# A change to a kernel

A Trainium2 kernel in Tile. Each change is traced through the code before it is run; then its result is given, and at the end why.

## The inputs

From the reference program:

~~~python
D_MODEL = 2048
BATCH = 1
SEQ = 256
DEPTH = 1
PLE_DIM = 256
EPS = 1e-6
SSM_WIDTH = D_MODEL // 2
SSM_GROUP = 16
SSM_GROUPS = SSM_WIDTH // SSM_GROUP
SSM_STATE = 64
DT_MIN = 1e-3
DT_MAX = 1e-1
N_HEADS = 8
N_KV_HEADS = 2
HEAD_DIM = 128
ATTN_WIDTH = N_HEADS * HEAD_DIM
Q_LORA_RANK = 512
IDX_HEADS = 16
IDX_DIM = 64
TOPK_MAX = 256
Q_BLOCK = 128
IN_SIZES = (SSM_WIDTH, SSM_WIDTH, Q_LORA_RANK, N_KV_HEADS * HEAD_DIM, N_KV_HEADS * HEAD_DIM,
            ATTN_WIDTH, IDX_DIM, IDX_HEADS, D_MODEL, D_MODEL)
IN_WIDTH = sum(IN_SIZES)
kernel_name = "hybrid_s5_dsa_gated_block"
~~~

The reference program's inputs, by name, type and shape:

~~~text
x: float32 [1, 256, 2048]
p: float32 [1, 1, 256, 256]
g_mix: float32 [1, 2048]
w_in: float32 [1, 2048, 8272]
g_q: float32 [1, 512]
w_uq: float32 [1, 512, 1024]
w_uq_idx: float32 [1, 512, 1024]
g_kidx: float32 [1, 64]
a_re: float32 [1, 64, 64]
a_im: float32 [1, 64, 64]
log_dt: float32 [1, 64]
b_re: float32 [1, 64, 64, 16]
b_im: float32 [1, 64, 64, 16]
c_re: float32 [1, 64, 16, 64]
c_im: float32 [1, 64, 16, 64]
d_skip: float32 [1, 1024]
w_glu: float32 [1, 1024, 2048]
w_ssm_out: float32 [1, 1024, 2048]
w_attn_out: float32 [1, 1024, 2048]
w_o: float32 [1, 2048, 2048]
g_ple: float32 [1, 2048]
w_ple_gate: float32 [1, 2048, 2048]
w_ple: float32 [1, 256, 2048]
g_ple_post: float32 [1, 2048]
g_final: float32 [2048]
~~~

## The kernel

This version passes the check below.

~~~python
import math
from contextlib import ExitStack
import concourse.bass as bass
import concourse.tile as tile
from concourse import mybir
from concourse.masks import make_identity
from concourse._compat import with_exitstack
F32 = mybir.dt.float32
F32R = mybir.dt.float32r
I32 = mybir.dt.int32
AF = mybir.ActivationFunctionType
ALU = mybir.AluOpType
AX = mybir.AxisListType
PSUM = bass.MemoryType.PSUM
DRAM = bass.MemoryType.DRAM
P = 128
T = 256
D = 2048
KT = 16
EPS = 1e-6
FILL = -3.0e38
MARK = -3.4028234663852886e38
NEG = -1.0e30
MAGIC = 12582912.0
VW = 336
GA1 = 3
NC = 4
CW = 512
OFF = 16
NWARM = 30
BUDGET = 1.3
TRLAG = 2
LASTU = 8
C_U, C_ZS, C_CQ, C_K, C_V, C_ZA, C_KI, C_GS, C_GA = 0, 1024, 2048, 2560, 2816, 3072, 4096, 4176, 6224
G_MIX, G_Q, G_PLE, G_DSK, G_KIDX = 0, 16, 20, 36, 44
N_GAIN = 45
@with_exitstack
def block_kernel(ctx: ExitStack, tc: tile.TileContext, A: dict, out: bass.AP):
    nc = tc.nc
    V, S, G, PE = nc.vector, nc.scalar, nc.gpsimd, nc.tensor
    TT, STT = nc.vector.tensor_tensor, nc.vector.scalar_tensor_tensor
    cp = ctx.enter_context(tc.tile_pool(name="cp", bufs=1))
    wp = ctx.enter_context(tc.tile_pool(name="wp", bufs=4))
    ev = ctx.enter_context(tc.tile_pool(name="ev", bufs=2))
    dp = ctx.enter_context(tc.tile_pool(name="dp", bufs=1, space=DRAM))
    pm = ctx.enter_context(tc.tile_pool(name="pm", bufs=3, space=PSUM))
    pa = ctx.enter_context(tc.tile_pool(name="pa", bufs=2, space=PSUM))
    psm = ctx.enter_context(tc.tile_pool(name="psm", bufs=1, space=PSUM))
    uid = [0]
    def nm(s):
        uid[0] += 1
        return f"{s}_{uid[0]}"
    def slot(tag, shape, dt=F32):
        return cp.tile(shape, dt, tag=tag, name=nm(tag))
    def const(s, shape, dt=F32):
        return cp.tile(shape, dt, tag=s, name=s)
    def etmp(tag, shape=(P, T), dt=F32, bufs=2):
        return ev.tile(list(shape), dt, tag=tag, name=nm(tag), bufs=bufs)
    def main_ps():
        return pm.tile([P, 512], F32, tag="main", name=nm("main"))
    def aux_ps():
        return pa.tile([P, 2, 512], F32, tag="aux", name=nm("aux"))
    def small_ps():
        return psm.tile([P, 512], F32, tag="small", name=nm("small"))
    NCH = A["wts"].shape[0]
    raws = {}
    dma_next = [0]
    chunks = []
    def issue_unit(between=None):
        n = dma_next[0]
        if n >= len(units):
            return
        c, h, cols = units[n][:3]
        kind, idx = chunks[c]
        r = wp.tile([P, 1024], F32, tag="raw", name=nm("raw"), bufs=5)
        src = (A["wts"][idx] if kind == "w" else A["wvk"][idx])[:, h * cols:(h + 1) * cols]
        q = 2 if between else 1
        for i in range(q):
            s = slice(i * cols // q, (i + 1) * cols // q)
            nc.sync.dma_start(r[:, s], src[:, s])
            if between and i == 0:
                between()
        raws[n] = r
        dma_next[0] += 1
    warm = cp.tile([P, T], mybir.dt.bfloat16, tag="rowA", name="warm")
    V.memset(warm, 0.0)
    wps = main_ps()
    gains = const("gains", [P, N_GAIN])
    xT = slot("S1", [P, KT, T])
    sabc = const("sabc", [P, 3, 32])
    def first_loads():
        def xload(q, k, n):
            q.dma_start(xT[:, k:k + n, :], A["xT"][:, k:k + n, :])
        nc.scalar.dma_start(gains, A["gains"])
        xload(nc.scalar, 0, 2)
        issue_unit(lambda: xload(nc.sync, 2, 2))
        xload(nc.sync, 4, 4)
        issue_unit()
        xload(nc.sync, 8, 4)
        xload(nc.sync, 12, 4)
        for i in range(3):
            issue_unit()
        nc.sync.dma_start(sabc, A["sabc"])
    def gcol(base, i, p0=0, p1=P):
        return gains[p0:p1, base + i:base + i + 1]
    ident = const("ident", [P, P])
    make_identity(nc, ident)
    ones = const("ones", [P, 2])
    V.memset(ones, 1.0)
    mhalf = const("mhalf", [P, 2])
    V.memset(mhalf, -0.5)
    first = const("first", [P, 2])
    def mm(o, l, r, start=True, stop=True, **kw):
        PE.matmul(o, l, r, start=start, stop=stop, **kw)
    def mm3(o, wh, wl, ah, al, start, stop):
        mm(o, wh, ah, start=start, stop=False)
        mm(o, wh, al, start=False, stop=False)
        mm(o, wl, ah, start=False, stop=stop)
    def transpose(o, i, idn):
        PE.matmul(o, i, idn, is_transpose=True)
    def rstd_cols(sq, n, denom, tag, more=None):
        v = (ev if tag == "rcq" else cp).tile([P, 2], F32, tag=tag + "_v", name=tag + "_v", bufs=1)
        if more is None:
            ps = small_ps()
            for t in range(2):
                mm(ps[:, 2 * t:2 * t + 2], sq[:n, t * P:(t + 1) * P], ones[:n, :])
            ss = ps[:, 0:4:2]
        else:
            ps = aux_ps()
            for m in (sq, more):
                for t in range(2):
                    mm(ps[:, t, 0:2], m[:n, t * P:(t + 1) * P], ones[:n, :], start=m is sq, stop=m is more)
            ss = ps[:, :, 0]
        V.tensor_scalar(v, ss, 1.0 / denom, EPS, ALU.mult, ALU.add)
        col = (ev if tag == "rcq" else cp).tile([P, 2], F32, tag=tag + "_c", name=tag + "_c", bufs=1)
        G.tensor_tensor(col, v, mhalf, ALU.pow)
        return col
    slots = {"row1": "rowA", "rowcq": "rowB"}
    def row_gen(sq, denom, tag, row):
        yield ("lag", 1)
        col = rstd_cols(sq, P, denom, tag)
        yield ("lag", 1)
        R[row] = row_of(col, row)
    def row_of(col, tag):
        ps = small_ps()
        for t in range(2):
            mm(ps[:, t * P:(t + 1) * P], col[:, t:t + 1].to_broadcast([P, P]), ident)
        row = cp.tile([P, T], F32, tag=slots[tag], name=tag)
        S.copy(row, ps[:, :T])
        return row
    units = []
    deferred = []
    step = [0]
    def defer(n, fn):
        deferred.append((step[0] + n, fn))
    def run_deferred(flush=False):
        while True:
            due = [d for d in deferred if flush or d[0] <= step[0]]
            if not due:
                return
            for d in due:
                deferred.remove(d)
            for d in due:
                d[1]()
    threads = []
    credit = [0.0]
    def spawn(gen, lag=0):
        t = [gen, step[0] + lag, False]
        threads.append(t)
        return t
    def spawn_first(gen):
        t = spawn(gen)
        threads.insert(0, threads.pop())
        return t
    def advance(t):
        try:
            r = next(t[0])
        except StopIteration:
            t[2] = True
            threads.remove(t)
            return 0.0
        if isinstance(r, tuple):
            t[1] = step[0] + r[1]
            return 0.0
        return r
    def pump(budget):
        credit[0] = min(credit[0] + budget, 3.0)
        while credit[0] > 0:
            ready = [t for t in threads if t[1] <= step[0]]
            if not ready:
                return
            credit[0] -= advance(ready[0])
    def drain(t):
        while not t[2]:
            advance(t)
    his, los = {}, {}
    R = {}
    def unit_tile(tag, u):
        j = u - (len(units) - LASTU)
        if 0 <= j < LASTU - 4:
            if j == 0:
                R[tag + "x"] = slot("S2" if tag == "hi" else "S3", [P, LASTU - 4, 1024], F32R)
            return R[tag + "x"][:, j, :]
        return wp.tile([P, 1024], F32R, tag=tag, name=nm(tag))
    def unit_hi(u):
        if u >= len(units):
            return
        cols = units[u][2]
        hi = unit_tile("hi", u)
        src = raws[u][:, :cols]
        q = 2 if u < 3 else 1
        for i in range(q):
            o = slice(i * cols // q, (i + 1) * cols // q)
            S.copy(hi[:, o], src[:, o])
        his[u] = hi
    def unit_lo(u):
        if u >= len(units):
            return
        cols = units[u][2]
        lo = unit_tile("lo", u)
        src = raws.pop(u)
        q = 2 if u < 3 else 1
        for i in range(q):
            o = slice(i * cols // q, (i + 1) * cols // q)
            TT(lo[:, o], src[:, o], his[u][:, o].bitcast(F32), ALU.subtract)
        los[u] = lo
    def add_chunk(u0, u1, cols=1024, idx=None):
        c = len(chunks)
        if idx is None:
            n = sum(1 for k in chunks if k[0] == "w")
            chunks.append(("w", n))
        else:
            chunks.append(("v", idx))
        units.append((c, 0, cols) + u0)
        units.append((c, 1, cols) + u1)
    def flush():
        run_deferred(True)
    def block_k16(act, evac, need=None, need1=None, M=P, acc=None, late=1, split=False):
        st = {}
        def go(h, hi, lo):
            ah, al = act()
            if h == 0:
                st["ps"] = (acc or main_ps)()
            ps = st["ps"]
            if split:
                for i, (w, a) in enumerate(((hi, ah), (lo, ah), (hi, al))):
                    for k in range(8):
                        kt = 8 * h + k
                        mm(ps[:M, :T], w[:, k * M:(k + 1) * M], a[:, kt, :], start=kt == 0 and i == 0,
                           stop=kt == 15 and i == 2)
            for k in range(0 if split else 8):
                kt = 8 * h + k
                mm3(ps[:M, :T], hi[:, k * M:(k + 1) * M], lo[:, k * M:(k + 1) * M], ah[:, kt, :], al[:, kt, :],
                    kt == 0, kt == 15)
            if h == 1:
                defer(late, lambda: evac(ps))
        return (lambda hi, lo: go(0, hi, lo), need), (lambda hi, lo: go(1, hi, lo), need1)
    def weave():
        units[-3], units[-2] = units[-2], units[-3]
    def block_tm(act, kts, evac, needs=None, aux=False):
        st = {}
        n = kts // 2
        def go(i, hi, lo):
            ah, al = act()
            if i == 0 and aux:
                ps = aux_ps()
                st["ps"] = [ps[:, 0, :], ps[:, 1, :]]
            elif i == 0:
                st["ps"] = [main_ps(), None]
            for h in range(2):
                if st["ps"][h] is None:
                    st["ps"][h] = main_ps()
                ps = st["ps"][h]
                hs = slice(h * P, (h + 1) * P)
                for k in range(2):
                    kt = 2 * i + k
                    w = slice(k * CW, (k + 1) * CW)
                    mm(ps, ah[:, kt, hs], hi[:, w], start=kt == 0, stop=False)
                    mm(ps, ah[:, kt, hs], lo[:, w], start=False, stop=False)
                    mm(ps, al[:, kt, hs], hi[:, w], start=False, stop=kt == kts - 1)
                if i == n - 1:
                    defer(h, lambda h=h, ps=ps: evac(h, ps))
        return [(lambda hi, lo, i=i: go(i, hi, lo), (needs or {}).get(i)) for i in range(n)]
    def add_tm(us):
        if len(us) == 1:
            us = us + [None]
        for a, b in zip(us[::2], us[1::2]):
            add_chunk(a, b)
    def block_small(act, kts, nblk, evacs, need=None):
        def go(hi, lo):
            ah, al = act()
            for b in range(nblk):
                ps = main_ps()
                for kt in range(kts):
                    o = (b * kts + kt) * P
                    mm3(ps[:, :T], hi[:, o:o + P], lo[:, o:o + P], ah[:, kt, :], al[:, kt, :], kt == 0, kt == kts - 1)
                defer(1, lambda ps=ps, e=evacs[b]: e(ps))
        return (go, need)
    def hilo(ap):
        return ap[:, 0], ap[:, 1]
    zs_d = dp.tile([8, P, T], F32, tag="zs_d", name="zs_d")
    za_d = dp.tile([8, P, T], F32, tag="za_d", name="za_d")
    gs_d = dp.tile([NC, 2, P, CW], F32, tag="gs_d", name="gs_d")
    ga_d = dp.tile([NC, 2, P, CW], F32, tag="ga_d", name="ga_d")
    def big_slot(tag, off=0):
        t = slot(tag, [P, KT * T + OFF], F32R)
        return t[:, off:off + KT * T].rearrange("p (k t) -> p k t", t=T)
    xgh = big_slot("XH")
    for t in ("sp_dt", "sp_mag", "sp_x"):
        const(t, [P, 32])
    for t in ("re_v", "re_c"):
        const(t, [P, 2])
    xgl = big_slot("XL")
    xsq = slot("S2", [P, KT, T])
    def xhi(ks):
        for k in ks:
            S.activation(xgh[:, k, :], xT[:, k, :], AF.Copy, scale=gcol(G_MIX, k))
    def xlo(ks):
        for k in ks:
            STT(xgl[:, k, :], xT[:, k, :], gcol(G_MIX, k), xgh[:, k, :].bitcast(F32), ALU.mult, ALU.subtract)
    def xnorm_gen():
        for h in range(2):
            S.activation(xsq[:, 8 * h:8 * h + 8, :], xT[:, 8 * h:8 * h + 8, :], AF.Square)
            yield 0.0
            yield ("lag", 1)
        for n in (8, 4, 2, 1):
            TT(xsq[:, 0:n, :], xsq[:, 0:n, :], xsq[:, n:2 * n, :], ALU.add)
            yield 1.0
        yield ("lag", 1)
        R["col1"] = rstd_cols(xsq[:, 0, :], P, D, "r1")
        yield ("lag", 1)
        R["row1"] = row_of(R["col1"], "row1")
    def xact():
        return xgh, xgl
    u = slot("S5", [P, 8, T])
    def ev_u(nb):
        def f(ps):
            drain(R["xnorm"])
            TT(u[:, nb, :].rearrange("p (r j m) -> p r j m", r=2, j=4),
               ps[:, :T].rearrange("p (m j r) -> p r j m", j=4, r=2),
               R["row1"].rearrange("p (m j r) -> p r j m", j=4, r=2), ALU.mult)
            if nb == 7:
                R["s5"] = spawn(s5_gen(), 1)
        return f
    ua = {}
    def first_acc(nb):
        def f():
            if nb == 0:
                ua["ps"] = aux_ps()
            return ua["ps"][:, nb, :]
        return f
    for nb in range(8):
        add_chunk(*block_k16(xact, ev_u(nb), acc=first_acc(nb) if nb < 2 else None,
                             late=(6, 5, 3, 2)[nb] if nb < 4 else 1, split=nb < 2))
        if nb == 1:
            weave()
    def ev_act(fn, dst, nb):
        def f(ps):
            t = etmp("t", bufs=9)
            TT(t, ps[:, :T], R["row1"], ALU.mult)
            def g():
                s = etmp("big", (P, CW), bufs=4)[:, :T]
                S.activation(s, t, fn)
                nc.scalar.dma_start(dst[nb], s)
            defer(1, g)
        return f
    def ev_gate(dst, nb):
        def f(h, ps):
            s = etmp("big", (P, CW), bufs=4)
            S.activation(s, ps, AF.Sigmoid, scale=R["col1"][:, h:h + 1])
            nc.scalar.dma_start(dst[nb, h], s)
        return f
    def ev_cq(nb):
        def f(ps):
            if nb == 0:
                R["cq"] = slot("S6", [P, 2, 4, T], F32R)
                R["cqacc"] = etmp("acc", bufs=1)
            t = etmp("t", bufs=9)
            TT(t, ps[:, :T], R["row1"], ALU.mult)
            hl = R["cq"]
            s = R["cqacc"] if nb == 0 else etmp("t", bufs=9)
            def a():
                S.activation(hl[:, 0, nb, :], t, AF.Copy, scale=gcol(G_Q, nb))
                S.activation(s, t, AF.Square)
            def g():
                STT(hl[:, 1, nb, :], t, gcol(G_Q, nb), hl[:, 0, nb, :].bitcast(F32), ALU.mult, ALU.subtract)
                if nb:
                    TT(R["cqacc"], R["cqacc"], s, ALU.add)
                if nb == 3:
                    R["cqt"] = spawn_first(row_gen(R["cqacc"], 512, "rcq", "rowcq"))
            defer(1, a)
            defer(2, g)
        return f
    ki = const("ki", [P, T])
    wtok = const("wtok", [P, 2, 16])
    def ev_k(nb):
        def f(ps):
            if nb == 0:
                R["kv"] = slot("kb", [P, 2, 2, T])
            TT(R["kv"][:, 0, nb, :], ps[:, :T], R["row1"], ALU.mult)
        return f
    vst = {}
    def ki_gen():
        kis, ssq, var, rk, kin = vst["kis"], vst["ssq"], vst["var"], vst["rk"], vst["kin"]
        yield ("lag", 1)
        for t in range(2):
            S.activation(kin[:, t, :64], kis[:, t, :64], AF.Square, accum_out=ssq[:, t:t + 1])
        yield ("lag", 1)
        V.tensor_scalar(var, ssq, 1.0 / 64, EPS, ALU.mult, ALU.add)
        G.tensor_tensor(rk, var, mhalf, ALU.pow)
        V.tensor_scalar(wtok, kis[:, :, 64:80], 0.03125, None, ALU.mult)
        yield ("lag", 1)
        for t in range(2):
            for d in range(2):
                V.tensor_scalar(kin[:, t, 64 * d:64 * d + 64], kis[:, t, :64], rk[:, t:t + 1], None, ALU.mult)
        yield 0.6
        yield ("lag", 1)
        ps = small_ps()
        for t in range(2):
            transpose(ps[:, t * P:(t + 1) * P], kin[:, t, :], ident)
        S.activation(ki, ps[:, :T], AF.Copy, scale=gcol(G_KIDX, 0))
    def vunit(i):
        def go(hi, lo):
            if i == 0:
                vst["ps"] = [main_ps(), main_ps()]
            for k in range(2):
                kt = 2 * i + k
                w = slice(k * VW, (k + 1) * VW)
                for t in range(2):
                    ps = vst["ps"][t][:, :VW]
                    ts_ = slice(t * P, (t + 1) * P)
                    mm(ps, xgh[:, kt, ts_], hi[:, w], start=kt == 0, stop=False)
                    mm(ps, xgh[:, kt, ts_], lo[:, w], start=False, stop=False)
                    mm(ps, xgl[:, kt, ts_], hi[:, w], start=False, stop=kt == 15)
            if i == 7:
                def e():
                    vst["kis"] = etmp("kis", (P, 2, 80), bufs=1)
                    vst["kin"] = etmp("kin", (P, 2, P), bufs=1)
                    for n in ("ssq", "var", "rk"):
                        vst[n] = etmp("k" + n, (P, 2), bufs=1)
                    for t in range(2):
                        c1 = R["col1"][:, t:t + 1]
                        V.tensor_scalar(vst["kis"][:, t, :], vst["ps"][t][:, 256:VW], c1, None, ALU.mult)
                        S.activation(R["kv"][:, 1, t, :], vst["ps"][t][:, :256], AF.Copy, scale=c1)
                    R["kit"] = spawn_first(ki_gen())
                defer(1, e)
        return (go, None)
    def ev_q(i):
        def f(ps):
            if i == 0:
                drain(R["cqt"])
                R["qq"] = slot("S2", [P, 16, T])
            TT(R["qq"][:, i, :], ps[:, :T], R["rowcq"], ALU.mult)
            if i == 15:
                R["attn"] = spawn(attn_gen(), 1)
        return f
    def ev_glu(nb):
        st = {}
        def fb(ps):
            st["b"] = etmp("t", bufs=9)
            S.activation(st["b"], ps[:, :T], AF.Sigmoid)
            st["z"] = etmp("zld", bufs=2)
            nc.sync.dma_start(st["z"], zs_d[nb])
        def fa(ps):
            if nb == 0:
                R["ys"] = slot("S3", [P, 2, 8, T], F32R)
            hl = R["ys"]
            t = etmp("t", bufs=9)
            TT(t, ps[:, :T], st["b"], ALU.mult)
            y = etmp("t", bufs=9)
            TT(y, t, st["z"], ALU.mult)
            defer(1, lambda: S.copy(hl[:, 0, nb, :], y))
            defer(2, lambda: TT(hl[:, 1, nb, :], y, hl[:, 0, nb, :].bitcast(F32), ALU.subtract))
        return [fb, fa]
    def ccol(nb):
        return slice(nb * CW, (nb + 1) * CW)
    def gate_load(src, nb):
        for h in range(2):
            g = etmp("big", (P, CW), bufs=4)
            nc.sync.dma_start(g, src[nb, h])
            R.setdefault("gld", {})[nb, h] = g
    def ring():
        R["ring"] = slot("S4", [P, 4, CW])
        R["ri"] = 0
    def tmp():
        R["ri"] += 1
        return R["ring"][:, R["ri"] % 4, :]
    def ev_sso(nb):
        def f(h, ps):
            if nb == 0 and h == 0:
                R["os"] = slot("S1", [P, 2, D])
            g = R["gld"].pop((nb, h))
            TT(R["os"][:, h, ccol(nb)], ps, g, ALU.mult)
        return f
    def to_channels(src, nb, done):
        ps = aux_ps()
        for h in range(2):
            for b in range(4):
                o = (b % 2) * T + h * P
                transpose(ps[:, b // 2, o:o + P], src[:, h, nb * CW + b * P:nb * CW + (b + 1) * P], ident)
        done(ps.rearrange("p a (b t) -> p (a b) t", b=2))
    def ev_ao(nb):
        def tr(ps):
            r = slice(4 * nb, 4 * nb + 4)
            S.copy(R["mh"][:, r, :], ps)
            TT(R["ml"][:, r, :], ps, R["mh"][:, r, :].bitcast(F32), ALU.subtract)
        def f(h, ps):
            if nb == 0 and h == 0:
                R["mh"] = slot("S2", [P, KT, T], F32R)
                R["ml"] = slot("S3", [P, KT, T], F32R)
                ring()
            g = R["gld"].pop((nb, h))
            t = tmp()
            TT(t, ps, g, ALU.mult)
            o = R["os"][:, h, ccol(nb)]
            TT(o, t, o, ALU.add)
            if h == 1:
                defer(TRLAG, lambda: to_channels(R["os"], nb, tr))
        return f
    def ev_o(nb):
        def tr(ps):
            for b in range(4):
                k = 4 * nb + b
                S.activation(R["x2h"][:, k, :], ps[:, b, :], AF.Copy, scale=gcol(G_PLE, k))
            for b in range(4):
                k = 4 * nb + b
                STT(R["x2l"][:, k, :], ps[:, b, :], gcol(G_PLE, k), R["x2h"][:, k, :].bitcast(F32),
                    ALU.mult, ALU.subtract)
        def f(h, ps):
            if nb == 0 and h == 0:
                R["x2"] = slot("S1", [P, 2, D])
                R["x2h"] = big_slot("XH", OFF)
                R["x2l"] = big_slot("XL", OFF)
                R["sq2"] = const("sq2", [P, 2, NC])
            x2 = R["x2"][:, h, ccol(nb)]
            TT(x2, ps, R["gld"].pop((nb, h)), ALU.add)
            S.activation(tmp(), x2, AF.Square, accum_out=R["sq2"][:, h, nb:nb + 1])
            if h == 1:
                defer(TRLAG, lambda: to_channels(R["x2"], nb, tr))
                if nb == NC - 1:
                    defer(1, lambda: R.__setitem__("r2", rstd_tok(R["sq2"], D, "r2")))
        return f
    def rstd_tok(sq, denom, tag):
        tile = (lambda n: etmp(n, (P, 2), bufs=1)) if tag == "r2" else (lambda n: const(n, [P, 2]))
        v = tile(tag + "_v")
        V.tensor_reduce(v, sq, AX.X, ALU.add)
        V.tensor_scalar(v, v, 1.0 / denom, EPS, ALU.mult, ALU.add)
        c = tile(tag + "_c")
        G.tensor_tensor(c, v, mhalf, ALU.pow)
        return c
    def pg_part(ps, h, c, j, late=0, final=False):
        x2 = R["x2"][:, h, c]
        n = c.stop - c.start
        s = tmp()[:, :n]
        S.activation(s, ps[:, :n], AF.Sigmoid, scale=R["r2"][:, h:h + 1])
        def g():
            TT(s, s, R["e"][:, h, c], ALU.mult)
            TT(x2, x2, s, ALU.add)
            S.activation(s, x2, AF.Square, accum_out=R["sq3"][:, h, j:j + 1])
            if not final:
                TT(x2, x2, R["gfin"][:, c], ALU.mult)
        defer(late, g)
    def ev_pg(nb):
        def f(h, ps):
            if nb == 0 and h == 0:
                R["sq3"] = const("sq3", [P, 2, NC + 1])
                V.memset(R["sq3"], 0.0)
            pg_part(ps, h, ccol(nb), nb, 0 if nb == NC - 1 else 1)
        return f
    last = []
    def last_half0():
        ev = ev_pg(NC - 1)
        def go(i, hi, lo):
            last.append((hi, lo))
            if i == 0:
                R["ps0"] = main_ps()
            last_mm(R["ps0"], 0, i, slice(0, CW))
            if i == LASTU - 1:
                defer(0, lambda: ev(0, R["ps0"]))
        return [(lambda hi, lo, i=i: go(i, hi, lo), None) for i in range(LASTU)]
    def last_mm(ps, h, i, c):
        hi, lo = last[i]
        ah, al = R["x2h"], R["x2l"]
        n = c.stop - c.start
        hs = slice(h * P, (h + 1) * P)
        for k in range(2):
            kt = 2 * i + k
            w = slice(k * CW + c.start, k * CW + c.stop)
            mm(ps[:, :n], ah[:, kt, hs], hi[:, w], start=kt == 0, stop=False)
            mm(ps[:, :n], ah[:, kt, hs], lo[:, w], start=False, stop=False)
            mm(ps[:, :n], al[:, kt, hs], hi[:, w], start=False, stop=kt == KT - 1)
    def half_sum(h):
        v = etmp(f"r3v{h}", (P, 2), bufs=1)
        V.tensor_reduce(v[:, 0:1], R["sq3"][:, h, :NC], AX.X, ALU.add)
        V.tensor_scalar(v[:, 0:1], v[:, 0:1], 1.0 / D, EPS, ALU.mult, ALU.add)
        return v
    def finish_half(h):
        v = half_sum(h) if h == 0 else R["s3"]
        if h:
            V.tensor_scalar(v[:, 0:1], R["sq3"][:, h, NC:NC + 1], 1.0 / D, v[:, 0:1], ALU.mult, ALU.add)
        G.tensor_tensor(v[:, 1:2], v[:, 0:1], mhalf[:, 0:1], ALU.pow)
        for q in range(4):
            o = R["x2"][:, h, ccol(q)]
            if q == 0:
                S.activation(o, o, AF.Copy, scale=v[:, 1:2])
            elif h and q == 3:
                V.tensor_scalar(o[:, :T], o[:, :T], v[:, 1:2], None, ALU.mult)
                STT(o[:, T:], o[:, T:], v[:, 1:2], R["gfin"][:, 3 * CW + T:], ALU.mult, ALU.mult)
            else:
                V.tensor_scalar(o, o, v[:, 1:2], None, ALU.mult)
            (nc.scalar if h and q % 3 == 0 else nc.sync).dma_start(out[h, :, ccol(q)], o)
    sm = {}
    def st_(name, shape=(P, 32), dt=F32):
        t = cp.tile(list(shape), dt, tag="sp_" + name, name="sp_" + name)
        sm[name] = t
        return t
    def pexp(o, x, k):
        xc, kf, r, q = st_(k + "xc"), st_(k + "kf"), st_(k + "r"), st_(k + "q")
        V.tensor_scalar(xc, x, -100.0, 100.0, ALU.max, ALU.min)
        V.tensor_scalar(kf, xc, 1.4426950408889634, MAGIC, ALU.mult, ALU.add)
        V.tensor_scalar(kf, kf, MAGIC, None, ALU.subtract)
        V.scalar_tensor_tensor(r, kf, -0.693145751953125, xc, ALU.mult, ALU.add)
        V.scalar_tensor_tensor(r, kf, -1.42860682030941723212e-6, r, ALU.mult, ALU.add)
        V.tensor_scalar(q, r, 1.0 / 5040, None, ALU.mult)
        for c in (1.0 / 720, 1.0 / 120, 1.0 / 24, 1.0 / 6, 0.5, 1.0):
            V.scalar_tensor_tensor(q, q, c, r, ALU.add, ALU.mult)
        V.tensor_scalar(kf, kf, -127.0, 127.0, ALU.max, ALU.min)
        ki_ = st_(k + "i", (P, 32), I32)
        V.tensor_scalar(ki_, kf, 127.0, 8388608.0, ALU.add, ALU.mult)
        V.scalar_tensor_tensor(o, q, 1.0, ki_.bitcast(F32), ALU.add, ALU.mult)
    are, aim, ldt = sabc[:, 0, :], sabc[:, 1, :], sabc[:, 2, :]
    NPOW = 7
    pre = const("pre", [P, NPOW, 32])
    psi = const("psi", [P, NPOW, 2, 32])
    def s5_small():
        def tt(o, a, b, op):
            V.tensor_tensor(o, a, b, op)
        dt, mag, x, th = st_("dt"), st_("mag"), st_("x"), st_("th")
        pexp(dt, ldt, "e")
        yield 3.0
        tt(x, dt, are, ALU.mult)
        pexp(mag, x, "e")
        yield 3.0
        tt(th, dt, aim, ALU.mult)
        yield 1.0
        kf = st_("kf")
        V.tensor_scalar(kf, th, 1.0 / (2 * math.pi), MAGIC, ALU.mult, ALU.add)
        V.tensor_scalar(kf, kf, MAGIC, None, ALU.subtract)
        for c in (-6.28125, -1.9340515136718750e-3, -1.25566566566703e-6):
            V.scalar_tensor_tensor(th, kf, c, th, ALU.mult, ALU.add)
        V.tensor_scalar(th, th, -3.1415925, 3.1415925, ALU.max, ALU.min)
        yield 1.0
        si, sh = st_("si"), st_("sh")
        S.activation(si, th, AF.Sin)
        S.activation(sh, th, AF.Sin, scale=0.5)
        yield ("lag", 1)
        cm, ab = st_("cm"), const("abar", [P, 3, 32])
        V.scalar_tensor_tensor(cm, sh, -2.0, sh, ALU.mult, ALU.mult)
        tt(cm, mag, cm, ALU.mult)
        abr, abi, nabi = ab[:, 0], ab[:, 1], ab[:, 2]
        tt(abr, mag, cm, ALU.add)
        tt(abi, mag, si, ALU.mult)
        V.tensor_scalar(nabi, abi, -1.0, None, ALU.mult)
        nr = st_("nr")
        V.scalar_tensor_tensor(nr, mag, -1.0, cm, ALU.add, ALU.add)
        yield 1.0
        t0, t1, rd = st_("exc"), st_("ekf"), st_("x")
        tt(t0, are, are, ALU.mult)
        tt(t1, aim, aim, ALU.mult)
        tt(t0, t0, t1, ALU.add)
        V.reciprocal(rd, t0)
        yield 1.0
        f = const("fre", [P, 2, 32])
        tt(t0, nr, are, ALU.mult)
        tt(t1, abi, aim, ALU.mult)
        tt(t0, t0, t1, ALU.add)
        tt(f[:, 0], t0, rd, ALU.mult)
        tt(t0, abi, are, ALU.mult)
        tt(t1, nr, aim, ALU.mult)
        tt(t0, t0, t1, ALU.subtract)
        tt(f[:, 1], t0, rd, ALU.mult)
        R["abar"], R["f"] = ab, f
    def s5_powers():
        abr, abi = R["abar"][:, 0], R["abar"][:, 1]
        def cmul(i, xr, xi, yr, yi):
            t0, t1 = st_("er"), st_("eq")
            tt = TT
            tt(t0, xi, yi, ALU.mult)
            tt(t1, xr, yr, ALU.mult)
            tt(pre[:, i], t1, t0, ALU.subtract)
            tt(t0, xr, yi, ALU.mult)
            tt(t1, xi, yr, ALU.mult)
            tt(psi[:, i, 1], t1, t0, ALU.add)
            V.tensor_scalar(psi[:, i, 0], psi[:, i, 1], -1.0, None, ALU.mult)
        cmul(0, abr, abi, abr, abi)
        yield 1.2
        for i, a, b in ((1, 0, 0), (2, 1, 0), (3, 1, 1), (4, 3, 3), (5, 4, 3), (6, 4, 4)):
            cmul(i, pre[:, a], psi[:, a, 1], pre[:, b], psi[:, b, 1])
            yield 1.2
    def bc(ap, n):
        return ap.unsqueeze(-1).to_broadcast(list(ap.shape) + [n])
    def s5_tables():
        yield from s5_small()
        ab, f = R["abar"], R["f"]
        for t in ("sqe", "sq2"):
            const(t, [P, 2, NC])
        const("sq3", [P, 2, NC + 1])
        slot("S4", [P, 8, T])
        slot("S6", [P, 8, T])
        big_slot("S7")
        slot("S3", [P, KT, T])
        bp = slot("S4", [P, 2, 32, 32])
        nc.sync.dma_start(bp, A["sb"])
        ct = slot("S3", [P, 2, 2, 32, 32])
        nc.sync.dma_start(ct[:, 0, 0], A["sc"][:, 0])
        ci = slot("S7", [P, 2, 32, 32])
        nc.sync.dma_start(ci[:, 0], A["sc"][:, 1])
        yield 0.0
        bb = slot("S1", [P, 2, 32, 2, 32])
        def cmul_v(o, xr, xi, yr, yi, op):
            TT(o, xr, bc(yr, 32), ALU.mult)
            yield 1.14
            TT(ci[:, 1], xi, bc(yi, 32), ALU.mult)
            yield 1.14
            TT(o, o, ci[:, 1], op)
            yield 1.14
        br, bi = bp[:, 0], bp[:, 1]
        Br, Bi = bb[:, 0, :, 1, :], bb[:, 1, :, 1, :]
        abr, abi, nabi = ab[:, 0], ab[:, 1], ab[:, 2]
        yield from cmul_v(Br, br, bi, f[:, 0], f[:, 1], ALU.subtract)
        yield from cmul_v(Bi, bi, br, f[:, 0], f[:, 1], ALU.add)
        yield from cmul_v(bb[:, 0, :, 0, :], Br, Bi, abr, abi, ALU.subtract)
        yield from cmul_v(bb[:, 1, :, 0, :], Bi, Br, abr, abi, ALU.add)
        S.activation(ct[:, 1, 0], ci[:, 0], AF.Copy, scale=-1.0)
        R["ct"] = ct
        R["s5b"] = spawn_first(s5_states(bb))
        yield from cmul_v(ct[:, 0, 1], ct[:, 0, 0], ci[:, 0], abr, abi, ALU.subtract)
        yield from cmul_v(ct[:, 1, 1], ct[:, 0, 0], ct[:, 1, 0], nabi, abr, ALU.add)
        yield from s5_powers()
    def s5_states(bb):
        yield ("lag", 1)
        bl = slot("S2", [P, 2, 16, P])
        for g in range(2):
            for c in range(2):
                ps = aux_ps()
                for i in range(8):
                    tp = 8 * g + i
                    transpose(ps[:, i // 4, (i % 4) * P:(i % 4 + 1) * P],
                              bb[:, c, 2 * tp:2 * tp + 2].rearrange("p t j c -> p (t j c)"), ident)
                for b in range(2):
                    S.copy(bl[:, c, 8 * g + 4 * b:8 * g + 4 * b + 4, :].rearrange("p a b -> p (a b)"), ps[:, b, :])
                yield 0.0
                yield ("lag", 1)
        ct = R["ct"]
        kb = slot("kb", [P, 8, P])
        G.memset(kb, 0.0)
        ps = aux_ps()
        for t in range(32):
            b, q = t // 4, t % 4
            o = ps[32 * q:32 * q + 32, 0, b * 32:(b + 1) * 32]
            mm(o, bb[:, 0, t, 1, :], ct[:, 0, 0, t, :], start=True, stop=False, skip_group_check=True)
            mm(o, bb[:, 1, t, 1, :], ct[:, 1, 0, t, :], start=False, stop=True, skip_group_check=True)
        yield 0.0
        yield ("lag", 1)
        for q in range(4):
            s = slice(32 * q, 32 * q + 32)
            V.tensor_copy(kb[s, :, s], ps[s, 0, 0:256].rearrange("p (b c) -> p b c", b=8))
        yield 1.5
        R["kb"] = kb
        while "ul" not in R or not R["s5t"][2]:
            yield ("lag", 1)
        ul = R["ul"]
        R["E"] = []
        for hf in range(2):
            E = slot("S1" if hf else "S7", [P, 2, 16, P])
            for g in range(4):
                ps = aux_ps()
                for i2 in range(2):
                    i = 8 * hf + 2 * g + i2
                    for c in range(2):
                        for par in range(2):
                            s = slice(64 * par, 64 * par + 64)
                            o = (2 * i2 + c) * P
                            mm(ps[:, par, o:o + P], bl[s, c, i, :], ul[s, i, :])
                for par in range(2):
                    S.copy(E.rearrange("p c t k -> p t c k")[:, 4 * g + par:4 * g + 4:2],
                           ps[:, par, :].rearrange("p (i c k) -> p i c k", i=2, c=2))
                yield 0.0
                yield ("lag", 1)
            R["E"].append(E)
    def s5_gen():
        ul = slot("S6", [P, 16, P])
        ulv = ul.rearrange("p (b h) k -> p b h k", h=2)
        for q in range(4):
            for j in range(2):
                nc.sync.dma_start(ulv[(q % 2) * 64 + j * 32:(q % 2) * 64 + j * 32 + 32, :, q // 2, :],
                                  u[32 * q:32 * q + 32, :, j * P:(j + 1) * P])
        R["ul"] = ul
        W = slot("S4", [P, 2, 2, 16, 32])
        for hf in range(2):
            while "E" not in R or len(R["E"]) <= hf:
                yield ("lag", 1)
            E = R["E"][hf]
            E5 = E.rearrange("p c t (j m) -> p c t j m", j=4)
            ts16 = slice(16 * hf, 16 * hf + 16)
            def cmadd(dst, src, pw, n):
                w0 = W[:, 0, :, :, :n]
                w1 = W[:, 1, :, :, :n]
                cr = pre[:, pw, ts16].unsqueeze(1).unsqueeze(3).to_broadcast([P, 2, 16, n])
                ci = psi[:, pw, :, ts16].unsqueeze(3).to_broadcast([P, 2, 16, n])
                cost = 1.15 if n > 8 else 0.56 if n > 1 else 0.2
                TT(w0, src, cr, ALU.mult)
                yield cost
                TT(w1, src[:, ::-1], ci, ALU.mult)
                yield cost
                TT(dst, dst, w0, ALU.add)
                yield cost
                TT(dst, dst, w1, ALU.add)
                yield cost
            for j in range(1, 4):
                yield from cmadd(E5[:, :, :, j, :], E5[:, :, :, j - 1, :], 0, 32)
            Z = E5[:, :, :, 3, :].rearrange("p c t (a b) -> p c t a b", b=4)
            for j in range(1, 4):
                yield from cmadd(Z[:, :, :, :, j], Z[:, :, :, :, j - 1], 3, 8)
            for a in range(1, 8):
                yield from cmadd(Z[:, :, :, a, 3:4], Z[:, :, :, a - 1, 3:4], 6, 1)
            for j in range(3):
                yield from cmadd(Z[:, :, :, 1:8, j], Z[:, :, :, 0:7, 3], 3 + j, 7)
            for j in range(3):
                yield from cmadd(E5[:, :, :, j, 1:32], E5[:, :, :, 3, 0:31], j, 31)
            R["s5o"] = spawn_first(s5_out(hf, E))
        while not R["s5o"][2]:
            yield ("lag", 1)
    def s5_out(hf, E):
        yield ("lag", 1)
        ct, kb = R["ct"], R["kb"]
        ps = aux_ps()
        for b in range(4):
            o = ps[:, b // 2, (b % 2) * 256:(b % 2) * 256 + 256]
            blk = 4 * hf + b
            ets = [(c, q, o[32 * q:32 * q + 32], E[:, c, 4 * b + q, :], 16 * hf + 4 * b + q)
                   for c in range(2) for q in range(4)]
            for c, q, r, e_, t in ets:
                mm(r[:, P:2 * P], ct[:, c, 0, t, :], e_, start=c == 0, stop=c == 1, skip_group_check=True)
            mm(o[:, 0:P], kb[:, blk, :], u[:, blk, 0:P], start=True, stop=False, skip_group_check=True)
            for c, q, r, e_, t in ets:
                mm(r[:, 32:P], ct[:, c, 1, t, :], e_[:, 0:96], start=False, stop=c == 1, skip_group_check=True)
                mm(r[:, 1:32], ct[:, c, 1, t, :], e_[:, 96:127], start=False, stop=c == 1, skip_group_check=True)
            yield 0.0
        if hf == 0:
            R["yg"] = slot("S7", [P, 2, 8, T], F32R)
        yg = R["yg"]
        yield ("lag", 1)
        ys = []
        for b in range(4):
            yv = etmp("t", bufs=9)
            STT(yv, u[:, 4 * hf + b, :], gcol(G_DSK, 4 * hf + b), ps[:, b // 2, (b % 2) * 256:(b % 2) * 256 + 256],
                ALU.mult, ALU.add)
            ys.append(yv)
            yield 0.45
        yield ("lag", 1)
        for b in range(4):
            blk = 4 * hf + b
            yf = etmp("t", bufs=9)
            S.activation(yf.rearrange("p (m j r) -> p r j m", j=4, r=2),
                         ys[b].rearrange("p (r j m) -> p r j m", r=2, j=4), AF.Gelu_apprx_tanh)
            S.copy(yg[:, 0, blk, :], yf)
            yield 0.0
            yield ("lag", 1)
            TT(yg[:, 1, blk, :], yf, yg[:, 0, blk, :].bitcast(F32), ALU.subtract)
            yield 0.4
    def attn_gen():
        drain(R["kit"])
        qq = R["qq"]
        kT, vv = R["kv"][:, 0], R["kv"][:, 1]
        L1 = slot("S5", [P, 8, T])
        S6t = slot("S6", [P, 2048])
        L0 = S6t[:, :1024].rearrange("p (h s) -> p h s", h=8)
        rls = slot("S4", [P, 2, 2, 2, T])
        for qt in (1, 0):
            n = T if qt else P
            qs = slice(qt * P, (qt + 1) * P)
            score = (etmp("acc", bufs=1) if qt else S6t[:, 1792:1920])[:, :n]
            for g in range(4):
                ps = aux_ps()
                for i in range(2):
                    for par in range(2):
                        s = slice(64 * par, 64 * par + 64)
                        mm(ps[:, par, i * n:(i + 1) * n], qq[s, 8 + 2 * g + i, qs], ki[s, :n])
                rl = rls[:, g % 2]
                S.activation(rl[:, :, :, :n], ps[:, :, :2 * n].rearrange("p r (i s) -> p r i s", i=2), AF.Relu)
                yield ("lag", 1)
                for i in range(2):
                    for par in range(2):
                        h = 4 * g + 2 * i + par
                        if h == 0:
                            V.tensor_scalar(score, rl[:, par, i, :n], wtok[:, qt, h:h + 1], None, ALU.mult)
                        else:
                            STT(score, rl[:, par, i, :n], wtok[:, qt, h:h + 1], score, ALU.mult, ALU.add)
                        yield 0.4
            G.affine_select(out=score, in_=score, pattern=[[-1, n]], compare_op=ALU.is_ge, fill=FILL,
                            base=qt * P, channel_multiplier=1)
            yield ("lag", 1)
            for r in range(8):
                m8 = etmp("m8", (P, 8), bufs=2)
                V.max(m8, score)
                V.match_replace(score, m8, score, MARK)
                yield 0.85
            G.affine_select(out=score, in_=score, pattern=[[-1, n]], compare_op=ALU.is_ge, fill=FILL,
                            base=qt * P, channel_multiplier=1)
            yield ("lag", 1)
            V.tensor_scalar(score, score, MARK, NEG, ALU.not_equal, ALU.mult)
            yield 0.3
            L = L1 if qt else L0
            mx = etmp(f"mx{qt}", (P, 8), bufs=1)
            sums = etmp(f"sums{qt}", (P, 8), bufs=1)
            for g in range(2):
                ps = aux_ps()
                for i in range(4):
                    mm(ps[:, i // 2, (i % 2) * n:(i % 2 + 1) * n], qq[:, 4 * g + i, qs], kT[:, g, :n])
                yield ("lag", 1)
                for i in range(2):
                    h = 4 * g + 2 * i
                    STT(L[:, h:h + 2, :], ps[:, i, :2 * n].rearrange("p (a s) -> p a s", a=2), 128 ** -0.5,
                        score.unsqueeze(1).to_broadcast([P, 2, n]), ALU.mult, ALU.add)
                    yield 0.65
            V.tensor_reduce(mx, L, AX.X, ALU.max, negate=True)
            yield 2.2
            for h in range(8):
                S.activation(L[:, h, :], L[:, h, :], AF.Exp, bias=mx[:, h:h + 1], accum_out=sums[:, h:h + 1])
            yield ("lag", 2)
            V.reciprocal(sums, sums)
            for h in range(8):
                V.tensor_scalar(L[:, h, :], L[:, h, :], sums[:, h:h + 1], None, ALU.mult)
                yield 0.3
        yield ("lag", 1)
        ya = big_slot("S7", OFF).rearrange("p (c h) t -> p c h t", c=2)
        R["ya"] = ya
        def fin(h, ps):
            z = zts.pop(h)
            y = etmp("t", bufs=9)
            TT(y, ps, z, ALU.mult)
            yield 0.4
            yield ("lag", 1)
            S.copy(ya[:, 0, h, :], y)
            yield 0.0
            yield ("lag", 1)
            TT(ya[:, 1, h, :], y, ya[:, 0, h, :].bitcast(F32), ALU.subtract)
            yield 0.4
        zts = {}
        for h in range(8):
            ps = aux_ps()
            transpose(ps[:, 0, 0:P], L0[:, h, :], ident)
            transpose(ps[:, 0, P:2 * P], L1[:, h, 0:P], ident)
            transpose(ps[:, 0, 2 * P:3 * P], L1[:, h, P:T], ident)
            pt = S6t[:, 1024 + 384 * (h % 2):1408 + 384 * (h % 2)]
            S.copy(pt, ps[:, 0, :3 * P])
            zts[h] = etmp("zld", bufs=2)
            nc.sync.dma_start(zts[h], za_d[h])
            yield 0.0
            yield ("lag", 1)
            kv = slice((h // 4) * P, (h // 4) * P + P)
            o = ps[:, 1, :T]
            mm(o, vv[:, 0, kv], pt[:, :T], start=True, stop=False, skip_group_check=True)
            mm(o[:, P:T], vv[:, 1, kv], pt[:, T:], start=False, stop=True, skip_group_check=True)
            yield ("lag", 1)
            yield from fin(h, o)
    def e_gen():
        e = R["e"]
        yield ("lag", 1)
        re = rstd_tok(R["sqe"], D, "re")
        yield ("lag", 1)
        for nb in range(NC):
            for h in range(2):
                o = e[:, h, ccol(nb)]
                STT(o, o, re[:, h:h + 1], R["gpost"][:, ccol(nb)], ALU.mult, ALU.mult)
                yield 0.7
    def ev_e(nb):
        def f(h, ps):
            if nb == 0 and h == 0:
                R["sqe"] = const("sqe", [P, 2, NC])
            V.tensor_copy(R["e"][:, h, ccol(nb)], ps)
            S.activation(tmp(), ps, AF.Square, accum_out=R["sqe"][:, h, nb:nb + 1])
            if nb == NC - 1 and h == 1:
                R["gpost"] = slot("S6", [P, D])
                nc.sync.dma_start(R["gpost"], A["grow"][0:1, :].to_broadcast([P, D]))
                R["gfin"] = slot("S5", [P, D])
                nc.sync.dma_start(R["gfin"], A["grow"][1:2, :].to_broadcast([P, D]))
                R["et"] = spawn(e_gen())
        return f
    for nb in range(8):
        add_chunk(*block_k16(xact, ev_act(AF.Silu, zs_d, nb)))
    for nb in range(NC):
        add_tm(block_tm(xact, KT, ev_gate(gs_d, nb)))
    for nb in range(8):
        add_chunk(*block_k16(xact, ev_act(AF.Silu, za_d, nb)))
    for nb in range(GA1):
        add_tm(block_tm(xact, KT, ev_gate(ga_d, nb)))
    for nb in range(4):
        add_chunk(*block_k16(xact, ev_cq(nb), need=["s5b"] if nb == 0 else None))
    for nb in range(2):
        add_chunk(*block_k16(xact, ev_k(nb)))
    for c in range(4):
        add_chunk(vunit(2 * c), vunit(2 * c + 1), cols=2 * VW, idx=c)
    for c in range(4):
        add_chunk(*[block_small(lambda: hilo(R["cq"]), 4, 2, [ev_q(4 * c + 2 * h), ev_q(4 * c + 2 * h + 1)])
                    for h in range(2)])
    for nb in range(8):
        eb, ea = ev_glu(nb)
        add_chunk(block_small(lambda: hilo(R["yg"]), 8, 1, [eb], need=["s5"] if nb == 0 else None), block_small(lambda: hilo(R["yg"]), 8, 1, [ea]))
    def pre_gate(src, nb):
        return lambda: gate_load(src, nb)
    for nb in range(GA1, NC):
        add_tm(block_tm(xact, KT, ev_gate(ga_d, nb)))
    for nb in range(NC):
        add_tm(block_tm(lambda: hilo(R["ys"]), 8, ev_sso(nb), {0: [pre_gate(gs_d, nb)]}))
    def split_p():
        ph = slot("S5", [P, 2, 2, T], F32R)
        S.copy(ph[:, 0], R["pT"])
        TT(ph[:, 1], R["pT"], ph[:, 0].bitcast(F32), ALU.subtract)
        R["ph"] = ph
    def load_p():
        R["pT"] = slot("S6", [P, 2, T])
        nc.sync.dma_start(R["pT"], A["pT"])
    for nb in range(NC):
        needs = {0: [pre_gate(ga_d, nb)]}
        if nb == 0:
            needs[0].append("attn")
        if nb == 1:
            needs[0].append(load_p)
        if nb == 3:
            needs[0].append(split_p)
        add_tm(block_tm(lambda: hilo(R["ya"]), 8, ev_ao(nb), needs))
    def start_e():
        R["e"] = slot("S7", [P, 2, D])
    for nb in range(0, NC, 2):
        es = [block_tm(lambda: hilo(R["ph"]), 2, ev_e(nb + i), {0: [start_e]} if nb + i == 0 else None, aux=True)
              for i in range(2)]
        add_chunk(es[0][0], es[1][0])
    for nb in range(NC):
        add_tm(block_tm(lambda: (R["mh"], R["ml"]), KT, ev_o(nb), {4: [pre_gate(A["xtok"], nb)]}))
        if nb == 0:
            units.insert(-5, units.pop(-9))
    for nb in range(NC - 1):
        add_tm(block_tm(lambda: (R["x2h"], R["x2l"]), KT, ev_pg(nb), {7: ["et"]} if nb == 0 else None))
    add_tm(last_half0())
    assert sum(1 for c in chunks if c[0] == "w") == NCH, (len(chunks), NCH)
    R["xnorm"] = spawn(xnorm_gen(), 2)
    R["s5t"] = spawn(s5_tables(), 7)
    first_loads()
    S.activation(first, mhalf, AF.Copy)
    for i in range(NWARM):
        mm(wps[:, :T], warm[:, :P], warm)
    unit_hi(0)
    xhi(range(8))
    unit_lo(0)
    xlo(range(8))
    unit_hi(1)
    unit_lo(1)
    unit_hi(2)
    xhi(range(8, 16))
    xlo(range(8, 16))
    for i in range(2):
        issue_unit()
    NU = len(units)
    for s in range(NU):
        step[0] = s
        fn, need = units[s][3:]
        for n in need or ():
            if callable(n):
                n()
            else:
                run_deferred()
                drain(R[n])
        fn(his.pop(s), los.pop(s))
        unit_hi(s + 3)
        run_deferred()
        unit_lo(s + 2)
        issue_unit()
        pump(BUDGET)
    flush()
    parts = [slice(0, CW // 2), slice(CW // 2, CW)]
    pss = []
    for j, c in enumerate(parts):
        pss.append(main_ps())
        for i in range(LASTU):
            last_mm(pss[j], 1, i, c)
        if j == 0:
            finish_half(0)
    base = (NC - 1) * CW
    for j, c in enumerate(parts):
        pg_part(pss[j], 1, slice(base + c.start, base + c.stop), NC - 1 + j, final=j == 1)
        flush()
        if j == 0:
            R["s3"] = half_sum(1)
    finish_half(1)
def _prepare(i):
    import numpy as np
    i = {k: np.asarray(v) for k, v in i.items()}
    f = np.ascontiguousarray
    w = i["w_in"][0]
    def k16(m):
        n = m.shape[1] // 128
        return m.reshape(16, 128, n, 128).transpose(2, 1, 0, 3).reshape(n, 128, 2048)
    def k8(m):
        n = m.shape[1] // 256
        return m.reshape(8, 128, n, 2, 128).transpose(2, 1, 3, 0, 4).reshape(n, 128, 2048)
    def k4(m):
        n = m.shape[1] // 512
        return m.reshape(4, 128, n, 4, 128).transpose(2, 1, 3, 0, 4).reshape(n, 128, 2048)
    def tm(m):
        g, n = m.shape[0] // 512, m.shape[1] // 512
        return m.reshape(g, 4, 128, n, 512).transpose(3, 0, 2, 1, 4).reshape(n * g, 128, 2048)
    def tm2(m):
        n = m.shape[1] // 1024
        return m.reshape(2, 128, n, 2, 512).transpose(2, 1, 3, 0, 4).reshape(n, 128, 2048)
    glu = i["w_glu"][0].reshape(1024, 2, 8, 128)
    glu = glu[:, ::-1].transpose(0, 2, 1, 3).reshape(1024, 2048)
    wts = np.concatenate([
        k16(w[:, C_U:C_U + 1024]),
        k16(w[:, C_ZS:C_ZS + 1024]),
        tm(w[:, C_GS:C_GS + 2048]),
        k16(w[:, C_ZA:C_ZA + 1024]),
        tm(w[:, C_GA:C_GA + CW * GA1]),
        k16(w[:, C_CQ:C_CQ + 512]),
        k16(w[:, C_K:C_K + 256]),
        k4(i["w_uq"][0]),
        k4(i["w_uq_idx"][0]),
        k8(glu),
        tm(w[:, C_GA + CW * GA1:C_GA + 2048]),
        tm(i["w_ssm_out"][0]),
        tm(i["w_attn_out"][0]),
        tm2(i["w_ple"][0]),
        tm(i["w_o"][0]),
        tm(i["w_ple_gate"][0]),
    ])
    wvk = np.concatenate([w[:, C_V:C_V + 256], w[:, C_KI:C_KI + 80]], axis=1)
    wvk = wvk.reshape(4, 4, 128, VW).transpose(0, 2, 1, 3).reshape(4, 128, 4 * VW)
    def cols(v):
        return v.reshape(-1, 128).T
    gk = np.zeros((128, 1), np.float32)
    gk[:64, 0] = i["g_kidx"][0]
    gk[64:, 0] = i["g_kidx"][0]
    gains = np.concatenate([cols(i["g_mix"][0]), cols(i["g_q"][0]), cols(i["g_ple"][0]),
                            cols(i["d_skip"][0]), gk], axis=1)
    grow = np.stack([i["g_ple_post"][0], i["g_final"]])
    xtok = i["x"][0].reshape(2, 128, 4, 512).transpose(2, 0, 1, 3)
    xT = i["x"][0].T.reshape(16, 128, 256)
    def gn(a):
        return a.reshape(32, 2, 64).transpose(1, 2, 0).reshape(128, 32)
    ldt = np.broadcast_to(i["log_dt"][0].reshape(64, 1), (64, 64))
    sabc = np.stack([gn(i["a_re"][0]), gn(i["a_im"][0]), gn(ldt)], axis=1)
    def pad(a):
        o = np.zeros((2, 64, 32, 2, 16), np.float32)
        a = a.reshape(32, 2, 64, 16)
        for g in range(2):
            o[g, :, :, g, :] = a[:, g].transpose(1, 0, 2)
        return o.reshape(128, 32, 32)
    sb = np.stack([pad(i["b_re"][0]), pad(i["b_im"][0])], axis=1)
    sc = np.stack([pad(i["c_re"][0].transpose(0, 2, 1)), pad(i["c_im"][0].transpose(0, 2, 1))], axis=1)
    return {
        "wts": f(wts), "wvk": f(wvk), "xT": f(xT.transpose(1, 0, 2)), "xtok": f(xtok), "grow": f(grow),
        "pT": f(i["p"][0, 0].T.reshape(2, 128, 256).transpose(1, 0, 2)),
        "gains": f(gains), "sabc": f(sabc), "sb": f(sb), "sc": f(sc),
    }
def kernel(**inputs):
    import numpy as _np
    import concourse.bacc as _bacc
    import concourse.tile as _tile
    from concourse import mybir as _mybir
    from concourse.bass_utils import run_bass_kernel_spmd as _run
    nc = _bacc.Bacc("TRN2", target_bir_lowering=False, num_devices=1)
    arrays, args = {}, {}
    for name, a in _prepare(inputs).items():
        arrays[f"in_{name}_dram"] = a
        args[name] = nc.dram_tensor(f"in_{name}_dram", a.shape, _mybir.dt.from_np(a.dtype), kind="ExternalInput").ap()
    o = nc.dram_tensor("out_0_dram", (2, 128, 2048), F32, kind="ExternalOutput").ap()
    with _tile.TileContext(nc) as tc:
        block_kernel(tc, args, o)
    r = _run(nc, [arrays], core_ids=[0])
    got = r.results[0]["out_0_dram"]
    return _np.ascontiguousarray(got.reshape(1, 256, 2048))
~~~

## The check

Each version is built for the chip and then run in the instruction-level simulator with its race detector on. The run must end, and the outputs must be finite and agree with the reference within bounds. A version can fail by a data race, a semaphore race, a deadlock, NaN or inf, wrong values, a read of memory that it has not written, or a refusal by the build. The simulator fills memory that was never written with NaN and refuses most reads of bytes that still belong to an earlier tile. Tile gives a tile its slot at its first write; tiles of one tag take their slots in the order in which the code first writes them, while other ready work may be reordered; a deadlock over slots is found when the kernel is built.

## Change 1, to the kernel above

~~~diff
--- before.py
+++ after.py
@@ -34,11 +34,17 @@
 C_U, C_ZS, C_CQ, C_K, C_V, C_ZA, C_KI, C_GS, C_GA = 0, 1024, 2048, 2560, 2816, 3072, 4096, 4176, 6224
 G_MIX, G_Q, G_PLE, G_DSK, G_KIDX = 0, 16, 20, 36, 44
 N_GAIN = 45
+class InOrder:
+    def __init__(self, tc, engine):
+        self.tc, self.engine = tc, engine
+    def __getattr__(self, name):
+        f = getattr(self.engine, name)
+        return lambda *a, **k: self.tc.keep_in_program_order(f(*a, **k))
 @with_exitstack
 def block_kernel(ctx: ExitStack, tc: tile.TileContext, A: dict, out: bass.AP):
     nc = tc.nc
-    V, S, G, PE = nc.vector, nc.scalar, nc.gpsimd, nc.tensor
-    TT, STT = nc.vector.tensor_tensor, nc.vector.scalar_tensor_tensor
+    V, S, G, PE = InOrder(tc, nc.vector), InOrder(tc, nc.scalar), nc.gpsimd, nc.tensor
+    TT, STT = V.tensor_tensor, V.scalar_tensor_tensor
     cp = ctx.enter_context(tc.tile_pool(name="cp", bufs=1))
     wp = ctx.enter_context(tc.tile_pool(name="wp", bufs=4))
     ev = ctx.enter_context(tc.tile_pool(name="ev", bufs=2))
~~~

### Trace

1. The diff, in order.
- New class `InOrder`: `__getattr__` returns a lambda that issues the engine's instruction and passes the result to `self.tc.keep_in_program_order`.
- `V` and `S` become wrapped; `G` and `PE` stay plain.
- `TT` and `STT` are now taken from wrapped `V`. Direct `nc.scalar.dma_start`, `nc.sync.dma_start` and `make_identity(nc, ident)` stay unwrapped.
- No tag, shape, index or bank changes. The helper's body is not printed; its name and the class name give its effect, program order per wrapped engine.

2. Does the Python flow change? `spawn`, `pump`, `defer` and `drain` use no instruction's return value, and `V.`/`S.` are only used for method calls. Operands, tiles and program order are the same. What changes is the scheduler's freedom: a later V or S instruction may no longer pass an earlier blocked one.

3. When can that matter? A new tile waits for a slot until every accessor of an old tile is done. If every slot is held and each old tile's last reader is on V or S and stands later in program order than the new tile's reader there, a cycle exists. So each tag needs its live count at every first write.

4. `raw`, bufs=5: five loads, then `unit_lo(0)` and `unit_lo(1)` precede loads 5 and 6. At step s, unit 7+s takes the slot of unit s+2, whose `unit_lo(s + 2)` is just above. Closed. `hi`, bufs=4: `unit_hi(s + 3)` takes the slot of unit s-1, whose matmuls are in step s-1. `lo` holds one fewer. Closed.

5. `main`, bufs=3. First trips: nb 2 starts at step 4 (evacuated at 8), nb 3 at step 6 (evacuated at 9), nb 4 at step 8 uses the slot of `wps`. Token-major blocks hold the old h1 plus two new tiles, which is 3. The query blocks write two tiles per step while two from the previous step are unread, which is 4. Does this cycle? The second tile's matmuls wait for the previous step's evacuation. Between them on V/S stands only `unit_hi(s + 3)`, which needs the matmuls of s-1. The blocked tile's own reader comes one step later. PE simply waits; closed.

6. `aux`, bufs=2, around the end of `ev_ao` and the `w_ple` blocks. After `units.insert(-5, units.pop(-9))` the order is e0, e1, e2, o0, o1, o2, e3, o3. Let s be the last unit of `ev_ao(3)`. `defer(h, ...)` places its h1 evacuation at s+1.
- s+1: e0 writes aux tile A. The h1 evacuation of `ev_ao` runs `defer(TRLAG, ...)`, due s+3. Left in the list: e0h1 (s+2), to_channels (s+3).
- s+2: e1 writes aux tile B. e0h1 and e1h0 run, and A is free. Left: to_channels (s+3), e1h1 (s+3), in that order.
- s+3: e2's matmuls write aux tile C in A's slot. `due` keeps list order: to_channels, e1h1, e2h0.

7. Live at to_channels: B (h1 unread) and C (both halves unread). `ps = aux_ps()` makes a third tile D. Its PE transposes cannot start until B or C is released. B needs e1h1: `V.tensor_copy(R["e"][:, h, ccol(nb)], ps)` and `S.activation(tmp(), ps, AF.Square, ...)`. C needs e2h0 and e2h1, later still.

8. What stands before e1h1 on those engines? `tr`: `S.copy(R["mh"][:, r, :], ps)` on S and `TT(R["ml"][:, r, :], ps, ...)` on V, both reading D. Under the original these wait while e1h1's copy and square go ahead, releasing B. With order kept: S.copy waits for the transposes, the transposes wait for B's slot, B waits for e1h1, and e1h1 stands behind S.copy and TT. The cycle closes on both engines.

9. Could a flush break it? `run_deferred()` as a need runs only for string needs; e1 and e2 have none. Could D take its slot before C? Tiles of one tag are first written in code order, and C's matmuls precede. Even if it did, C would wait for e0, D or B without altering that three tiles compete for two slots while e1h1 stands behind D's readers.

10. `small`, bufs=1, is always read directly after its matmuls, so it closes. Values and races are untouched, as added ordering removes no wait.

11. Forecast: a slot cycle on `aux` at step s+3, certain on every schedule that honours program order, found at build before any data could be judged.

Verdict before the run: it deadlocks (chance of passing: 5 in 100).

### Result

The version deadlocked.

~~~text
DeadlockException: Deadlock detected!
Tile S5_943_6404 (needed by I-6405, InstDMACopy from kernel.py::994) is waiting for a slot of tag 'S5' of pool 'cp' (bufs=1); all of that tag's slots are held by S5_896_6133.
Tile big_1007_6769 (needed by I-6770, InstDMACopy from kernel.py::486) is waiting for a slot of tag 'big' of pool 'ev' (bufs=4); all of that tag's slots are held by big_946_6410, big_947_6412, big_978_6598, big_979_6600.
Tile raw_925_6305 (needed by I-6306, InstDMACopy from kernel.py::86) is waiting for a slot of tag 'raw' of pool 'wp' (bufs=5); all of that tag's slots are held by raw_904_6174, raw_908_6203, raw_911_6223, raw_916_6248, raw_920_6271.
Tile aux_923_6288 (needed by I-6289, InstMatmult from kernel.py::126) is waiting for a slot of tag 'aux' of pool 'pa' (bufs=2); all of that tag's slots are held by aux_917_6250, aux_921_6273.
If the tiles on a line above must be live at the same time, raise bufs= for their tag or give some of them another tag.
  line 1184, in kernel: with _tile.TileContext(nc) as tc:
~~~

## Trying a fix

Steps 6 to 8 found it: aux_923_6288 is tile D of `to_channels`, and aux_917_6250 and aux_921_6273 are B and C, which fill bufs=2. The ordered `V` and `S` set it off. `TRLAG` must place D's readers where only one other aux tile stays unread.

~~~diff
--- before.py
+++ after.py
@@ -30,5 +30,5 @@
 NWARM = 30
 BUDGET = 1.3
-TRLAG = 2
+TRLAG = 1
 LASTU = 8
 C_U, C_ZS, C_CQ, C_K, C_V, C_ZA, C_KI, C_GS, C_GA = 0, 1024, 2048, 2560, 2816, 3072, 4096, 4176, 6224
~~~

At s+2 the list becomes e0h1, to_channels, e1h0. Tile A is released before D's transposes, so B and D fill the two slots, and D is read before e2 writes C. Each wait then points to earlier `V` and `S` work. The transposed blocks of `ev_o` also move one step earlier, still after their `x2` writes. No space is added; the remaining risk is a later order cycle that this one hid. Chance of passing: 87 in 100.

The patched version passed the check.

The run confirms that `TRLAG = 1` with `V` and `S` still in order builds, ends and gives values within bounds; the patched version was not run on a chip. It cures the fault and keeps the whole change. It gives up one step between a block's second-half evacuation and its transposes, in which other matmuls could run. `ev_o` shares `TRLAG`, so its transposes move too; no run tested whether they needed to.

## Why change 1 failed

Tiles of one tag take slots in code order, a settled rule, and a slot is free only after every accessor of its tile is done. The change adds program order per engine, by `keep_in_program_order`, whose body is not printed. The passing kernel has the same deferrals; there e1's readers could go ahead of `tr`, so e1's tile was released and the transposes could start.

On a chip. The build stops while the instructions are being ordered, so no program exists and nothing reaches a chip.

The trace in hindsight. The forecast was right, by the real cause, and steps 6 to 8 decided it. One side argument in step 9 is false: with D placed before C, "three tiles compete for two slots while e1h1 stands behind D's readers" was said to leave the cycle unaltered. Tile A is free by then, so D would take its slot, `tr` would run, e1's second half would follow and release B, and C would get a slot. The code order of first writes, which step 9 also cites, excludes that case at s+3. The patched version puts D before C in the code itself, and it passed. Steps 1 and 2 rested on the name of the unprinted `keep_in_program_order`; the deadlock fits that reading.

To carry over. When engines are pinned to program order, check at each first write of a full tag whether every slot holder still has an access that stands, on a pinned engine, behind an instruction that waits, directly or through others, for the new tile. Include deferred callbacks in the order they actually run.
